# A change to a kernel

A Trainium2 kernel in raw Bass. Each change is traced through the code before it is run; then its result is given, and at the end why.

## The inputs

From the reference program:

~~~python
D_MODEL = 1024
BATCH = 1
SEQ = 512
DEPTH = 1
CHUNK = 64
EPS = 1e-6
FOX_HEADS = 8
FOX_DH = 64
Q_BLOCK = 128
GDN_HEADS = 4
GDN_DK = 128
GDN_DV = 128
CONV_W = 4
PEER_HEADS = 8
N_KEYS = 128
N_EXPERTS = N_KEYS * N_KEYS
PEER_DQ = 256
PEER_TOPK = 16
PEER_BLOCK = 128
FOX_W = FOX_HEADS * FOX_DH
GDN_KW = GDN_HEADS * GDN_DK
GDN_VW = GDN_HEADS * GDN_DV
SPLITS = (FOX_W, FOX_W, FOX_W, FOX_HEADS, GDN_KW, GDN_KW, GDN_VW, GDN_VW, GDN_HEADS, GDN_HEADS, D_MODEL, D_MODEL)
IN_W = sum(SPLITS)
kernel_name = "hybrid_fox_gdn_peer_block"
_drawn_inputs = setup_inputs
def setup_inputs(seed: int = 0) -> dict:
    key = jax.random.key(seed)
    ks = jax.random.split(key, 24)
    f32 = jnp.float32
    D = D_MODEL
    def nrm(k, shape, scale):
        return jax.random.normal(k, shape, f32) * scale
    def gain(k, shape):
        return 1.0 + 0.01 * jax.random.normal(k, shape, f32)
    dt = jnp.exp(jax.random.uniform(ks[9], (DEPTH, GDN_HEADS), f32, math.log(1e-3), math.log(0.1)))
    return {
        "x": nrm(ks[0], (BATCH, SEQ, D), 1.0),
        "c": nrm(ks[1], (BATCH, D), 1.0),
        "w_ada": nrm(ks[2], (DEPTH, D, 6 * D), 0.5 * D ** -0.5),
        "b_ada": nrm(ks[3], (DEPTH, 6 * D), 0.02),
        "g_pre_mix": gain(ks[4], (DEPTH, D)),
        "g_post_mix": gain(ks[5], (DEPTH, D)),
        "w_in": nrm(ks[6], (DEPTH, D, IN_W), D ** -0.5),
        "b_fgate": 3.0 + 0.1 * jax.random.normal(ks[7], (DEPTH, FOX_HEADS), f32),
        "fox_w_o": nrm(ks[8], (DEPTH, FOX_W, D), FOX_W ** -0.5),
        "conv_w": nrm(ks[10], (DEPTH, CONV_W, 2 * GDN_KW + GDN_VW), CONV_W ** -0.5),
        "a_log": jnp.log(jax.random.uniform(ks[11], (DEPTH, GDN_HEADS), f32, 1.0, 16.0)),
        "dt_bias": dt + jnp.log(-jnp.expm1(-dt)),
        "gdn_norm_w": gain(ks[12], (DEPTH, GDN_DV)),
        "gdn_w_o": nrm(ks[13], (DEPTH, GDN_VW, D), GDN_VW ** -0.5),
        "b_branch_gate": nrm(ks[14], (DEPTH, 2, D), 0.02),
        "w_out": nrm(ks[15], (DEPTH, D, D), D ** -0.5),
        "g_pre_ffn": gain(ks[16], (DEPTH, D)),
        "g_post_ffn": gain(ks[17], (DEPTH, D)),
        "peer_w_query": nrm(ks[18], (DEPTH, D, PEER_HEADS * PEER_DQ), D ** -0.5),
        "peer_keys1": nrm(ks[19], (DEPTH, N_KEYS, PEER_DQ // 2), (PEER_DQ // 2) ** -0.5),
        "peer_keys2": nrm(ks[20], (DEPTH, N_KEYS, PEER_DQ // 2), (PEER_DQ // 2) ** -0.5),
        "peer_u": nrm(ks[21], (DEPTH, N_EXPERTS, D), D ** -0.5),
        "peer_v": nrm(ks[22], (DEPTH, N_EXPERTS, D), D ** -0.5),
    }
def setup_inputs(seed=0):
    import zlib
    import numpy as np
    out = dict(_drawn_inputs(seed))
    spreads = {}
    factors = {'g_pre_mix': 2.699,
     'g_post_mix': 3.088,
     'gdn_norm_w': 3.849,
     'b_branch_gate': 3.715,
     'g_post_ffn': 8.0}
    for name, (base, spread) in spreads.items():
        noise = np.random.default_rng([zlib.crc32(name.encode()), seed]).standard_normal(out[name].shape)
        drawn = base * np.exp(spread * noise) if base else spread * noise
        out[name] = __import__('jax').numpy.asarray(drawn.astype(out[name].dtype))
    for name, factor in factors.items():
        out[name] = (out[name] * factor).astype(out[name].dtype)
    return out
~~~

## The kernel

This version passes the check below. Parts that the changes do not touch are left out, as marked.

~~~python
from contextlib import ExitStack
import numpy as np
import concourse.bass as bass
from concourse import mybir
P = 128
D = 1024
KD = D // P
S = 512
NT = S // P
HS = S // 2
HT = NT // 2
FH, FDH = 8, 64
GH = 4
CH = 64
CONV = 4
PH = 8
NK = 128
TOPK = 16
EPS = 1e-6
# ... lines 20 to 25 left out
NDG = 4
LAG = (2, 2)
# ... lines 28 to 34 stand in the diff
N_F = 12
N_MIX = 3 * KD
N_ROW = 4 * KD
N_OUT = KD
N_Q = 16
W_COL = 0
W_CONV = W_COL + N_COL
W_GZ = W_CONV + N_CONV
W_F = W_GZ + N_GZ
W_ROW = W_F + N_F
# ... lines 45 to 58 left out
def deltanet_stages(u):
# ... lines 60 to 64 left out
        for n in (2 * g, 2 * g + 1):
            out += [(("ws", n), 0.9), (("os", n), 1.8)]
# ... lines 67 to 73 stand in the diff
def last_stages(u):
    out = [(("onorm", u), 1.8)]
# ... lines 76 to 88 stand in the diff
    return sum(added_by_pe(m) for m in range(n))
PE_FIRST = count_pe(NEXP)
# ... lines 91 to 97 left out
def build_order():
    order = []
# ... lines 100 to 106 stand in the diff
    cut = [stage for stage, _ in last].index(("sc", 0, 0)) + 1
    now(last[:cut])
# ... lines 109 to 142 left out
}
def jobs_of(stage):
# ... lines 145 to 150 stand in the diff
        out += [("PT", u, n - 2)] if 2 <= n < FH * HT + 2 else []
        return out + ([("O", u, (n - 3) // HT)] if n >= 3 and (n - 3) % HT == 0 else [])
# ... lines 153 to 156 left out
    if name == "out":
        u, half, c = a
# ... lines 159 to 165 left out
def psum_jobs(order):
    table, used, turn = {}, [0] * 8, 0
    for item in order:
        if item[0] != "pe":
            continue
        for job in jobs_of(item[1:]):
# ... lines 172 to 176 left out
            used[bank] += 1
# ... lines 178 to 185 stand in the diff
    with ctx:
        def sb(name, shape, dt=F32):
            return ctx.enter_context(nc.sbuf_tensor(name, shape, dt))
        def sem(name):
            return ctx.enter_context(nc.semaphore(name))
        ident = sb("ident", [P, P])
        ones = sb("ones", [P, P])
# ... lines 193 to 197 left out
        eps = sb("eps", [P, 1])
# ... lines 199 to 206 stand in the diff
        scale1 = sb("scale1", [P, KD])
        shift1 = sb("shift1", [P, KD])
        stat = sb("stat", [P, 56])
# ... lines 210 to 212 left out
        X = sb("X", [P, NT, D])
        mods = sb("mods", [P, 4, D])
        H2 = sb("H2", [P, NT, D])
# ... lines 216 to 218 left out
        kaug = sb("kaug", [P, FH, S])
        qaug = sb("qaug", [P, FH, HS])
        Vr = sb("Vr", [P, NT, S])
        gT = sb("gT", [P, N_CONV, HS])
        gzT = sb("gzT", [P, GH, HS])
        OT = sb("OT", [P, NT, HS])
        OBT = sb("OBT", [P, GH, HS])
        scores0 = sb("scores0", [P, HEADS, 2 * NK])
        FT = sb("FT", [P, 4, S])
        St = sb("St", [P, S])
        diag = sb("diag", [P, NDG, P])
        work = sb("work", [P, 2, 2 * NK])
# ... lines 231 to 238 left out
        dots = [sb(f"dots{p}", [P, TOPK]) for p in range(2)]
        acts = [sb(f"acts{p}", [P, TOPK]) for p in range(2)]
# ... lines 241 to 249 left out
        high = X[:, HT:NT, :].rearrange("p a (b t) -> p (a b) t", t=HS)
        Z, T1, T2, T3, T4 = (high[:, n, :] for n in range(5))
# ... lines 252 to 264 stand in the diff
            [kaug[:, t, :] for t in range(FH)] + [Vr[:, t, :] for t in range(NT)]
            + [qaug[:, 2 * t:2 * t + 2, :].rearrange("p a b -> p (a b)") for t in range(4)]
# ... lines 267 to 276 left out
        def bank(job):
            return PS[:, jobs[job][0], :]
# ... lines 279 to 284 left out
        x_landed = sem("x_landed")
        x2_landed = sem("x2_landed")
# ... lines 287 to 289 left out
        small_landed = sem("small_landed")
        aug_landed = sem("aug_landed")
        out_landed = sem("out_landed")
        pool_chain = sem("pool_chain")
        consts_ready = sem("consts_ready")
# ... lines 295 to 305 stand in the diff
        rows_ready = sem("rows_ready")
        cum_ready = sem("cum_ready")
# ... lines 308 to 322 left out
        ob_ready = sem("ob_ready")
# ... lines 324 to 329 stand in the diff
        top_ready = sem("top_ready")
        gate_ready = sem("gate_ready")
        dot_ready = sem("dot_ready")
        gelu_ready = sem("gelu_ready")
# ... lines 334 to 346 left out
        def wait_full(eng, job):
            eng.wait_ge(full[jobs[job][0]], jobs[job][1])
        def wait_free(eng, job):
            eng.wait_ge(free[jobs[job][0]], jobs[job][1])
        def frees(ins, job):
            ins.then_inc(free[jobs[job][0]], 1)
        def bcast(ap, n):
            return ap.unsqueeze(2).to_broadcast([ap.shape[0], ap.shape[1], n])
        def heads(ap):
            return ap.rearrange("p (h m) -> p h m", h=GH)
        def mid(ap, n):
            return ap.unsqueeze(1).to_broadcast([ap.shape[0], n, ap.shape[1]])
# ... lines 359 to 375 left out
        def _(sp):
# ... lines 377 to 390 left out
            sp.dma_start(hT[:, :, :], x_cols[1]).then_inc(xc_landed, 16)
# ... lines 392 to 398 left out
            for i in range(NT):
                sp.wait_ge(fin_ready, i + 1)
                sp.dma_start(out[i], X[:, i, :]).then_inc(out_landed, 16)
            sp.wait_ge(out_landed, 16 * NT)
        @block.gpsimd
        def _(pool):
            n_chain = [0]
            def link(ins):
# ... lines 407 to 412 stand in the diff
            pool.dma_start(convw[:, :, :], conv_cols).then_inc(small_landed, 16)
            link(pool.memset(small_b[:, :], 0.0))
# ... lines 415 to 426 stand in the diff
            link(pool.affine_select(out=blk, in_=blk, compare_op=ALU.is_ge, fill=0.0,
                                    base=0, pattern=[[-CH, P // CH], [0, CH]], channel_multiplier=1))
            link(pool.affine_select(out=near[:, :], in_=ones[:, :], compare_op=ALU.is_gt, fill=0.0,
                                    base=0, pattern=[[1, P]], channel_multiplier=-1))
            blk = near[:, :].rearrange("p (b i) -> p b i", i=16)
            link(pool.affine_select(out=blk, in_=blk, compare_op=ALU.is_ge, fill=0.0,
                                    base=0, pattern=[[-16, P // 16], [0, 16]], channel_multiplier=1))
# ... lines 434 to 445 left out
            pool.wait_ge(small_landed, 7 * 16)
            win = wsm_in.rearrange("p (k m) -> p k m", k=KD)
            link(pool.tensor_copy(wsm[:, :, 0:8], win[:, :, 0:8]))
# ... lines 449 to 454 stand in the diff
                    in_offset=bass.IndirectOffsetOnAxis(ap=idx_sb[p][:, k:k + 1], axis=0),
# ... lines 456 to 462 left out
            for n in range(NEXP + V_BEHIND):
                if n < NEXP:
# ... lines 465 to 467 left out
                    if n >= U_SLOTS[0]:
                        pool.wait_ge(dot_ready, n + 1 - U_SLOTS[0])
# ... lines 470 to 488 left out
            with pool.Fori(1, HEADS // 2) as b:
                for p in range(2):
                    head = b * 2 + (HEADS + p)
                    pool.wait_ge(idx_ready, head + 1)
                    pool.sem_inc(seen_pool, 1)
                    for k in range(0, TOPK, 2):
                        pool.wait_ge(dot_ready, head * TOPK + (k + 2 - U_SLOTS[1]))
                        pool.sem_inc(seen_pool, 1)
# ... lines 497 to 499 left out
                        pool.sem_inc(seen_pool, 1)
# ... lines 501 to 503 left out
        def _(act):
            n_chain = [0]
            def link(ins):
                n_chain[0] += 1
                ins.then_inc(act_chain, 1)
# ... lines 509 to 518 stand in the diff
                    act.activation(sq[:, k, :], hT[:, k, :], ACT.Square).then_inc(sq_ready, 1)
            def norm(u):
# ... lines 521 to 523 left out
                act.wait_ge(mod_cols, 2)
                for k in range(KD):
                    act.wait_ge(root_ready, KD * u + k + 1)
                    act.activation(hT[:, k, :], hT[:, k, :], ACT.Identity, bias=shift1[:, k:k + 1],
                                   scale=scale1[:, k:k + 1]).then_inc(h_ready, 1)
            def conv_silu_of(u, c):
                act.wait_ge(conv_ready, N_CONV * u + c + 1)
# ... lines 531 to 566 left out
                def stage(u, c):
                    wait_full(act, (which, u, c))
                    ps = bank((which, u, c))
                    span = cols(u)
                    act.mul(dst[0:FDH, 2 * c, span], ps[0:FDH, 0:HS], scale)
                    frees(act.mul(dst[0:FDH, 2 * c + 1, span], ps[FDH:P, 0:HS], scale), (which, u, c))
                return stage
            def fv(u, c):
                wait_full(act, ("fv", u, c))
# ... lines 576 to 597 stand in the diff
                      ("cols", u))
# ... lines 599 to 602 left out
            def att(u, n):
                if n < FH * HT:
                    act.wait_ge(smax_ready, FH * HT * u + n + 1)
# ... lines 606 to 627 left out
                def stage(g):
                    for job, name in pairs:
                        wait_full(act, (job, g))
                        frees(act.copy(dn[g // HT][name], bank((job, g))), (job, g))
# ... lines 632 to 644 left out
            def onorm(u):
                for j in range(2):
                    wait_full(act, ("oss", u, j))
                    frees(act.activation(dn[u][("u", "w")[j]], bank(("oss", u, j)), ACT.Sqrt, bias=eps[:, 0:1],
                                         scale=1.0 / P), ("oss", u, j))
            def gated(which, n):
# ... lines 651 to 665 stand in the diff
                                        accum_out=stat[:, 8 + 2 * t + half:9 + 2 * t + half]))
                link(act.activation(stat[:, 16 + t:17 + t], stat[:, 8 + 2 * t:9 + 2 * t], ACT.Identity,
# ... lines 668 to 677 stand in the diff
                    wait_full(act, ("h2T", t, half))
                    frees(act.copy(hT[:, 4 * half:4 * half + 4, i * P:(i + 1) * P],
# ... lines 680 to 687 left out
            def gate_exp(n, p):
                act.wait_ge(top_ready, n + 1)
                act.activation(gate[p][:, 0:TOPK], tops[p][:, :], ACT.Exp, bias=gate[p][:, TOPK:TOPK + 1],
                               accum_out=gate[p][:, TOPK + 1:TOPK + 2]).then_inc(gate_ready, 1)
# ... lines 692 to 697 stand in the diff
                act.mul(PS[:, BANK_Y + 1, :], nothing, 0.0).then_inc(y_zero, 1)
            def keep(t, static):
                if static:
                    act.wait_ge(y_whole, t + 1)
                    row = H2[:, t, :]
                else:
                    act.wait_ge(e_free, (t + 1) * (PH * TOPK) + LATER)
                    act.sem_inc(seen_act, 1)
                    row = H2[:, bass.ds(t, 1), :].rearrange("p a b -> p (a b)")
                act.copy(row[:, 0:S], PS[:, BANK_Y, :])
                act.copy(row[:, S:D], PS[:, BANK_Y + 1, :]).then_inc(y_out, 1)
                act.wait_ge(y_out, t + 1)
                if not static:
                    act.sem_inc(seen_act, 1)
            def root(t, static):
                if t if static else True:
                    act.wait_ge(fss_ready, t)
                if not static:
                    act.sem_inc(seen_act, 1)
                row = H2[:, t, :] if static else H2[:, bass.ds(t, 1), :].rearrange("p a b -> p (a b)")
                act.activation(flat[:, 0:D], row, ACT.Square, accum_out=stat[:, 32:33]).then_inc(fsq_ready, 1)
                act.wait_ge(fsq_ready, t + 1)
                if not static:
                    act.sem_inc(seen_act, 1)
                elif t:
                    act.wait_ge(fin_ready, t)
                act.activation(stat[:, 36:37], stat[:, 32:33], ACT.Sqrt, bias=eps[:, 0:1],
                               scale=1.0 / D).then_inc(fss_ready, 1)
            def sums(t):
                if t:
                    keep(t - 1, True)
# ... lines 729 to 748 stand in the diff
            for t in range(HT):
# ... lines 750 to 762 left out
        def _(dve):
            n_chain = [0]
            def link(ins):
# ... lines 766 to 807 stand in the diff
                dve.tensor_tensor_scan(CF[0:FH, :], scan_a[0:FH, :], T2[0:FH, :], carry[:, 0:1] if u else 0.0,
                                       ALU.mult, ALU.add).then_inc(cum_ready, 1)
                dve.wait_ge(cum_ready, 3 * u + 1)
# ... lines 811 to 818 stand in the diff
                link(dve.scalar_tensor_tensor(out=T2[a0:a1, :], in0=Z[a0:a1, :], scalar=0.0, in1=T1[a0:a1, :],
                                              op0=ALU.max, op1=ALU.add))
                link(dve.tensor_scalar(T2[a0:a1, :], T2[a0:a1, :], small_b[a0:a1, 2:3], -1.0, ALU.mult, ALU.mult))
                dve.tensor_tensor_scan(T3[a0:a1, :], scan_a[a0:a1, :], T2[a0:a1, :], 0.0, ALU.mult,
                                       ALU.add).then_inc(g_ready, 1)
                dve.wait_ge(g_ready, 2 * u + 1)
                g3 = T3[a0:a1, :].rearrange("p (n i) -> p n i", i=CH)
# ... lines 826 to 831 stand in the diff
            def conv(u, c):
                wait_free(dve, ("conv", u, c))
# ... lines 834 to 853 left out
                    dve.tensor_reduce(stat[:, n % 2:n % 2 + 1], bank(("S", u, n))[:, 0:w], AX.X, ALU.max,
                                      negate=True).then_inc(smax_ready, 1)
# ... lines 856 to 913 left out
                def stage(g):
                    t = dn[g // HT][name]
                    wait_full(dve, (job, g))
                    frees(dve.tensor_tensor(out=t, in0=bank((job, g)), in1=t, op=ALU.add), (job, g))
                    wait_free(dve, (job, g))
# ... lines 919 to 944 left out
            def onorm(u):
                for j in range(2):
# ... lines 947 to 952 left out
                    dve.tensor_tensor(out=o, in0=o, in1=gzT[:, 2 * j:2 * j + 2, :].rearrange("p a t -> p (a t)"),
                                      op=ALU.mult).then_inc(ob_ready, 2)
            def yab(u, c):
                wait_full(dve, ("yab", u, c))
                wait_free(dve, ("ga", u, c))
                wait_free(dve, ("gb", u, c))
                if c or u:
                    dve.wait_ge(mix_ready, KD * u + c)
                frees(dve.tensor_tensor(out=FT[:, 1, :], in0=bank(("yab", u, c)), in1=FT[:, 0, :], op=ALU.mult),
                      ("yab", u, c))
                wait_free(dve, ("yab", u, c))
# ... lines 964 to 987 stand in the diff
                dve.wait_ge(h2_ready, t + 1)
# ... lines 989 to 1077 left out
            def finish(t, at_t):
                dve.wait_ge(fss_ready, t + 1)
                chain(dve.reciprocal(stat[:, 44:45], stat[:, 36:37]))
                chain(dve.scalar_tensor_tensor(out=at_t(H2), in0=at_t(H2), scalar=stat[:, 44:45],
                                               in1=mods[:, 3, :], op0=ALU.mult, op1=ALU.mult))
# ... lines 1083 to 1094 stand in the diff
            for j in range(N_Q // 2):
# ... lines 1096 to 1119 left out
        def _(pe):
            n_w = [0]
            def weights(n, u=0):
                use = n_w[0]
                assert USES[use] == n and (use >= N_W) == (u == 1)
                n_w[0] += 1
                pe.wait_ge(w_landed[use % RING], 16 * (use // RING + 1))
                return ring[:, use % RING, :, :]
            def past(ins, first):
                if first and n_w[0] > 1:
                    ins.then_inc(w_used, 1)
            def begin(job):
                b, n = jobs[job]
                if n > 1:
                    pe.wait_ge(free[b], n - 1)
# ... lines 1135 to 1164 stand in the diff
                    ins = pe.matmul(ps[0:68, 0:HS], wsm[:, k, :], hT[:, k, :], start=(k == 0), stop=(k == KD - 1))
                done(ins, ("small", u))
# ... lines 1167 to 1172 left out
                def stage(u, c):
                    w = weights(base(c), u)
                    ps = begin((name, u, c))
                    done(project(w, ps[:, 0:HS], hT), (name, u, c))
# ... lines 1177 to 1190 left out
            def cols(u):
                pe.wait_ge(rows_ready, 3 * (u + 1))
                ps = begin(("cols", u))
                for i in range(HT):
                    ins = pe.transpose(ps[:, i * P:(i + 1) * P], R[:, i * P:(i + 1) * P], ident[:, :])
# ... lines 1196 to 1202 stand in the diff
                if n < FH * HT:
# ... lines 1204 to 1209 left out
                if 2 <= n < FH * HT + 2:
                    t = HT * u + unit(n - 2)[1]
                    pe.wait_ge(pn_ready, FH * HT * u + n - 1)
# ... lines 1213 to 1372 left out
            def x1(u, i):
                t = HT * u + i
                pe.wait_ge(h2_ready, t + 1)
                for half in range(2):
                    ps = begin(("h2T", t, half))
                    for k in range(4):
                        ins = pe.transpose(ps[:, k * P:(k + 1) * P],
                                           H2[:, t, half * S + k * P:half * S + (k + 1) * P], ident[:, :])
                    done(ins, ("h2T", t, half))
# ... lines 1382 to 1406 left out
            def expert(h, k):
# ... lines 1408 to 1415 left out
                if h % PH == PH - 1 and k == TOPK - 1:
                    pe.wait_ge(vec_used, n + 1 - count_pe(n + 1))
                    for half in range(2):
                        ins = pe.matmul(PS[:, BANK_Y + half, :], ident[:, :],
                                        vec_sum[h // PH][:, half * S:(half + 1) * S],
# ... lines 1421 to 1427 stand in the diff
                ("pe", "att"): att, ("pe", "spread"): spread, ("pe", "kv"): kv_, ("pe", "kk"): kk_,
# ... lines 1429 to 1437 left out
            with pe.Fori(HT, NT) as t:
                pe.wait_ge(y_zero, t + 1)
                pe.sem_inc(seen_pe, 1)
# ... lines 1441 to 1449 left out
def kernel(x, c, w_ada, b_ada, g_pre_mix, g_post_mix, w_in, b_fgate, fox_w_o, conv_w, a_log, dt_bias,
# ... lines 1451 to 1458 left out
    def cols(v):
        return np.asarray(v).reshape(-1, P).T
    wi = np.asarray(w_in)[0]
    cut = np.cumsum([0, 512, 512, 512, FH, 512, 512, 512, 512, GH, GH, D, D])
    fq, fk, fv, f, gq, gk, gv, gz, beta, decay, ga, gb = (wi[:, a:b] for a, b in zip(cut[:-1], cut[1:]))
    ada = np.asarray(w_ada)[0]
    mix = np.stack([tiles(ga), tiles(gb), np.concatenate([tiles(fox_w_o[0]), tiles(gdn_w_o[0])], axis=2)], axis=1)
    w_tiles = np.concatenate([
        tiles(ada[:, 0:2 * D]), tiles(gq), tiles(gk), tiles(gv), tiles(gz), tiles(fq), tiles(fk), tiles(fv),
        tiles(ada[:, 2 * D:6 * D]), mix.reshape(3 * KD, P, D), tiles(w_out[0]), tiles(peer_w_query[0])], axis=0)
    small = np.concatenate([f, beta, decay], axis=1).reshape(KD, P, 16).transpose(1, 0, 2).reshape(P, KD * 16)
    bias = np.asarray(b_ada)[0]
    arrays = {
        "x_rows": np.asarray(x)[0].reshape(NT, P, D).transpose(1, 0, 2),
        "x_cols": np.asarray(x)[0].T.reshape(KD, P, 2, HS).transpose(2, 1, 0, 3),
        "c_cols": cols(c),
# ... lines 1475 to 1484 stand in the diff
        "peer_v": np.asarray(peer_v)[0],
# ... lines 1486 to 1493 left out
    hybrid_block(nc, out=out, **args)
    return run(nc, [fed], core_ids=[0]).results[0]["out_x"].reshape(1, S, D)
~~~

## The check

Each version is built for the chip and then run in the instruction-level simulator with its race detector on. The run must end, and the outputs must be finite and agree with the reference within bounds. A version can fail by a data race, a semaphore race, a deadlock, NaN or inf, wrong values, a read of memory that it has not written, or a refusal by the build. The simulator fills memory that was never written with NaN and refuses most reads of bytes that still belong to an earlier tile.

## Change 1, to the kernel above

~~~diff
--- before.py
+++ after.py
@@ -28,7 +28,7 @@
 PE_LAG = 3
 HEADS = HT * PH
 NEXP = HEADS * TOPK
-VEC_K = (1, 3, 5, 7, 9, 11, 13, 15)
+VEC_K = (1, 3, 6, 9, 11, 14)
 N_COL = 2 * KD
 N_CONV = 12
 N_GZ = 4
@@ -67,7 +67,9 @@
     return out
 def first_stages(u):
     out = [(("norm", u), 3.4), (("small", u), 3.4)]
-    out += [(("conv", u, c), 3.4) for c in range(N_CONV)] + [(("gz", u, c), 3.4) for c in range(N_GZ)]
+    convs = [(("conv", u, c), 3.4) for c in range(N_CONV)]
+    out += convs[0:2] + [(("small1", u), 0.0)] + convs[2:4] + [(("small2", u), 0.0)] + convs[4:]
+    out += [(("gz", u, c), 3.4) for c in range(N_GZ)]
     out += [(("unit", u, j), 0.9) for j in range(4)]
     out += [((w, u, c), 3.4) for w in ("fq", "fk", "fv") for c in range(4)]
     return out + [(("cols", u), 0.2)]
@@ -76,13 +78,15 @@
     for c in range(KD):
         out += [(("ga", u, c), 3.4), (("gb", u, c), 3.4), (("yab", u, c), 3.4)]
     out += [(("out", u, half, c), 3.4) for half in range(2) for c in range(4)]
+    for step in ("mixed", "added", "squared", "modulated"):
+        out += [((step, u, i), 2.5) for i in range(HT)]
     out += [(("x1", u, i), 0.5) for i in range(HT)]
     out += [(("qy", u, 0), 6.8)]
     for j in range(N_Q // 2):
         out += ([(("qy", u, j + 1), 6.8)] if j + 1 < N_Q // 2 else []) + [(("sc", u, j), 1.8)]
     return out
 def mod_stages():
-    return [x for m in range(N_ROW // 4) for x in ((("mod", m), 2.0), (("modx", m), 0.9))]
+    return [(("row", c), 6.8) for c in range(N_ROW // 4)]
 def added_by_pe(n):
     return n % TOPK not in VEC_K
 def count_pe(n):
@@ -100,7 +104,7 @@
     def now(stages):
         for stage, _ in stages:
             order.extend([("pe",) + stage, ("post",) + stage])
-    now([(("ada_col",), 0)])
+    now([(("ada_col", c), 0) for c in range(N_COL // 4)])
     now(first_stages(0))
     now(woven(woven(attention_stages(0), deltanet_stages(0)), mod_stages()))
     last = last_stages(0)
@@ -145,6 +149,8 @@
     name, *a = stage
     if name == "norm":
         return [("xsq", *a)]
+    if name in ("small1", "small2", "mixed", "added", "squared", "modulated"):
+        return []
     if name == "att":
         u, n = a
         out = [("S", u, n)] if n < FH * HT else []
@@ -178,8 +184,8 @@
             assert job not in table
             table[job] = (bank, used[bank])
     return table
-def hybrid_block(nc, x_rows, x_cols, c_cols, w_tiles, w_small, b_small, ada_cols, gains_cols,
-                 conv_cols, keys_t, peer_u, peer_v, out):
+def hybrid_block(nc, x_rows, x_cols, c_cols, w_tiles, w_small, b_small, ada_cols, ada_rows, gains_cols,
+                 gain_rows, conv_cols, keys_t, peer_u, peer_v, out):
     order = build_order()
     jobs = psum_jobs(order)
     ctx = ExitStack()
@@ -199,8 +205,9 @@
         scan_a = sb("scan_a", [68, HS])
         silu_c = sb("silu_c", [P, KD])
         small_b = sb("small_b", [P, 4])
-        bcol = sb("bcol", [P, N_COL + N_ROW])
-        gcols = sb("gcols", [P, 6 * KD + 1])
+        bcol = sb("bcol", [P, N_COL])
+        gcols = sb("gcols", [P, 3 * KD + 1])
+        mcol = sb("mcol", [P, N_COL])
         convw = sb("convw", [P, N_CONV, CONV])
         tails = sb("tails", [P, N_CONV, CONV - 1])
         keys = sb("keys", [P, 2, NK])
@@ -252,13 +259,13 @@
         CF = T3
         wsm = X[:, HT:NT, :].rearrange("p a d -> p (a d)")[:, 5 * HS:5 * HS + KD * 68].rearrange(
             "p (k m) -> p k m", k=KD)
-        wsm_in = FT[:, 3, 0:KD * 16]
+        wsm_in = OT[:, 0, 0:KD * 16]
         sq = FT[:, :, :].rearrange("p a (b t) -> p (a b) t", b=2)
         flat = FT[:, :, :].rearrange("p a t -> p (a t)")
         pads = [flat[:, n * 260:n * 260 + HS + CONV - 1] for n in range(2)]
         mixT = qaug[:, :, :]
-        mod_diag = work[:, :, :].rearrange("p a b -> p (a b)")
-        mod_col = stat[:, 48:52]
+        silu_cb = Vr[:, HT:NT, :].rearrange("p a (k m) -> p (a k) m", m=P)
+        grow = scores0[:, 0:12, :].rearrange("p (a b) k -> p a (b k)", a=3)
         vec_sum = (H2[:, NT - 1, :], scores0[:, 0:4, :].rearrange("p a b -> p (a b)"))
         space = (
             [tile[:, t * S:(t + 1) * S] for tile in own for t in range(2)],
@@ -295,11 +302,14 @@
         act_chain = sem("act_chain")
         dve_chain = sem("dve_chain")
         silu_ready = sem("silu_ready")
-        mod_diag_ready = sem("mod_diag_ready")
+        silub_ready = sem("silub_ready")
+        base_ready = sem("base_ready")
+        rows_landed = sem("rows_landed")
         sq_ready = sem("sq_ready")
         mod_cols = sem("mod_cols")
         root_ready = sem("root_ready")
         h_ready = sem("h_ready")
+        abs_ready = sem("abs_ready")
         ln_ready = sem("ln_ready")
         g_ready = sem("g_ready")
         gexp_ready = sem("gexp_ready")
@@ -324,6 +334,7 @@
         sig_used = sem("sig_used")
         mix_ready = sem("mix_ready")
         mroot_ready = sem("mroot_ready")
+        xroot_ready = sem("xroot_ready")
         x1_ready = sem("x1_ready")
         h2_ready = sem("h2_ready")
         idx_ready = sem("idx_ready")
@@ -407,6 +418,12 @@
                 n_chain[0] += 1
                 ins.then_inc(pool_chain, 1)
                 pool.wait_ge(pool_chain, n_chain[0])
+            link(pool.memset(ones[:, :], 1.0))
+            link(pool.memset(ident[:, :], 0.0))
+            link(pool.affine_select(out=ident[:, :], in_=ident[:, :], compare_op=ALU.not_equal, fill=1.0,
+                                    base=0, pattern=[[-1, P]], channel_multiplier=1))
+            link(pool.memset(eps[:, :], EPS))
+            pool.sem_inc(base_ready, 1)
             pool.dma_start(wsm_in, w_small).then_inc(small_landed, 16)
             pool.dma_start(bcol[:, :], ada_cols).then_inc(small_landed, 16)
             pool.dma_start(gcols[:, :], gains_cols).then_inc(small_landed, 16)
@@ -415,12 +432,6 @@
             pool.dma_start(small_b[0:FH, 0:1], b_small[0:FH, :]).then_inc(small_landed, 16)
             pool.dma_start(small_b[64:64 + GH, 0:1], b_small[FH:FH + GH, :]).then_inc(small_landed, 16)
             pool.dma_start(small_b[64:64 + GH, 1:2], b_small[FH + GH:FH + 2 * GH, :]).then_inc(small_landed, 16)
-            pool.dma_start(X[:, 0:HT, :], x_rows[:, 0:HT, :]).then_inc(x_landed, 16)
-            link(pool.memset(ones[:, :], 1.0))
-            link(pool.memset(eps[:, :], EPS))
-            link(pool.memset(ident[:, :], 0.0))
-            link(pool.affine_select(out=ident[:, :], in_=ident[:, :], compare_op=ALU.not_equal, fill=1.0,
-                                    base=0, pattern=[[-1, P]], channel_multiplier=1))
             link(pool.affine_select(out=causal[:, :], in_=ones[:, :], compare_op=ALU.is_ge, fill=0.0,
                                     base=0, pattern=[[1, P]], channel_multiplier=-1))
             blk = causal[:, :].rearrange("p (b i) -> p b i", i=CH)
@@ -449,6 +460,10 @@
             link(pool.tensor_copy(wsm[:, :, 32:36], win[:, :, 8:12]))
             link(pool.tensor_copy(wsm[:, :, 64:68], win[:, :, 12:16]))
             pool.sem_inc(consts_ready, 1)
+            pool.dma_start(mods[:, :, :].rearrange("p a b -> p (a b)"),
+                           ada_rows.partition_broadcast(P)).then_inc(rows_landed, 16)
+            pool.dma_start(grow.rearrange("p a b -> p (a b)"), gain_rows.partition_broadcast(P)).then_inc(rows_landed, 16)
+            pool.dma_start(X[:, 0:HT, :], x_rows[:, 0:HT, :]).then_inc(x_landed, 16)
             def gather(table, p, k, slot, landed):
                 pool.indirect_dma_start(
                     out=slot, out_offset=None, in_=table,
@@ -509,10 +524,11 @@
                 act.wait_ge(act_chain, n_chain[0])
             act.wait_ge(c_landed, 16)
             act.activation(silu_c[:, :], silu_c[:, :], ACT.Silu).then_inc(silu_ready, 1)
-            act.wait_ge(consts_ready, 1)
-            def modx(m):
-                wait_full(act, ("modx", m))
-                frees(act.copy(mods[:, m // 2, (m % 2) * S:(m % 2 + 1) * S], bank(("modx", m))), ("modx", m))
+            act.wait_ge(silu_ready, 1)
+            act.wait_ge(base_ready, 1)
+            for k in range(KD):
+                ins = act.mul(silu_cb[:, k, :], ones[:, :], silu_c[:, k:k + 1])
+            ins.then_inc(silub_ready, 1)
             def squares(u):
                 act.wait_ge(xc_landed, 16 * (u + 1))
                 for k in range(KD):
@@ -576,22 +592,21 @@
                 frees(act.copy(Vr[:, HT * u:HT * u + HT, c * P:(c + 1) * P],
                                bank(("fv", u, c))[:, 0:HS].rearrange("p (i m) -> p i m", i=HT)), ("fv", u, c))
             def small(u):
-                wait_free(act, ("small", u))
-                link(act.activation(T1[0:68, :], Z[0:68, :], ACT.Abs))
+                act.wait_ge(abs_ready, u + 1)
                 link(act.activation(T1[0:68, :], T1[0:68, :], ACT.Exp, scale=-1.0))
-                link(act.activation(T1[0:68, :], T1[0:68, :], ACT.Ln, bias=ones[0:68, 0:1]))
                 link(act.activation(T2[32:32 + GH, :], Z[32:32 + GH, :], ACT.Exp, scale=-1.0))
                 if not u:
                     link(act.activation(small_b[64:64 + GH, 2:3], small_b[64:64 + GH, 1:2], ACT.Exp))
+                link(act.activation(T1[0:68, :], T1[0:68, :], ACT.Ln, bias=ones[0:68, 0:1]))
                 act.sem_inc(ln_ready, 1)
-                act.wait_ge(cum_ready, 3 * (u + 1))
-                for h in range(FH):
-                    act.dma_start(qaug[64:65, h, :], CF[h:h + 1, :]).then_inc(aug_landed, 16)
-                    act.dma_start(kaug[65:66, h, HS * u:HS * (u + 1)], CF[32 + h:33 + h, :]).then_inc(aug_landed, 16)
+            def small2(u):
                 act.wait_ge(g_ready, 2 * (u + 1))
                 act.activation(T4[32:32 + GH, :], T3[64:64 + GH, :], ACT.Exp).then_inc(gexp_ready, 1)
                 act.copy(R[0:GH, :], T3[64:64 + GH, :]).then_inc(rows_ready, 1)
                 act.activation(R[96:96 + GH, :], T4[64:64 + GH, :], ACT.Exp, scale=-1.0).then_inc(rows_ready, 1)
+                act.wait_ge(cum_ready, 3 * (u + 1))
+                act.dma_start(qaug[64:65, :, :], CF[0:FH, :]).then_inc(aug_landed, 16)
+                act.dma_start(kaug[65:66, :, HS * u:HS * (u + 1)], CF[32:32 + FH, :]).then_inc(aug_landed, 16)
             def cols(u):
                 wait_full(act, ("cols", u))
                 frees(act.copy(rcols[:, :, :], bank(("cols", u))[:, 0:HT * P].rearrange("p (i m) -> p i m", i=HT)),
@@ -651,15 +666,15 @@
                 def stage(u, c):
                     if c >= 1 and n == 0:
                         act.wait_ge(sig_used, KD * u + c)
+                    if u and c == 1 and n == 0:
+                        act.wait_ge(ob_ready, GH * (u + 1))
+                        act.dma_start(X[:, HT:NT, :], x_rows[:, HT:NT, :]).then_inc(x2_landed, 16)
                     wait_full(act, (which, u, c))
                     frees(act.activation(FT[:, 0, n * HS:(n + 1) * HS], bank((which, u, c))[:, 0:HS], ACT.Sigmoid,
                                          bias=gcols[:, KD * (n + 1) + c:KD * (n + 1) + c + 1]), (which, u, c))
                 return stage
-            def x1(u, i):
+            def mixed(u, i):
                 t = HT * u + i
-                if i == 0 and u:
-                    act.wait_ge(ob_ready, GH * (u + 1))
-                    act.dma_start(X[:, HT:NT, :], x_rows[:, HT:NT, :]).then_inc(x2_landed, 16)
                 for half in range(2):
                     wait_full(act, ("mix", t, half))
                     link(act.activation(FT[:, 0, :], bank(("mix", t, half)), ACT.Square,
@@ -668,10 +683,12 @@
                                     bias=stat[:, 9 + 2 * t:10 + 2 * t]))
                 act.activation(stat[:, 20 + t:21 + t], stat[:, 16 + t:17 + t], ACT.Sqrt, bias=eps[:, 0:1],
                                scale=1.0 / D).then_inc(mroot_ready, 1)
+            def squared(u, i):
+                t = HT * u + i
                 act.wait_ge(x1_ready, t + 1)
                 link(act.activation(flat[:, 0:D], X[:, t, :], ACT.Square, accum_out=stat[:, 24 + t:25 + t]))
                 act.activation(stat[:, 28 + t:29 + t], stat[:, 24 + t:25 + t], ACT.Sqrt, bias=eps[:, 0:1],
-                               scale=1.0 / D).then_inc(mroot_ready, 1)
+                               scale=1.0 / D).then_inc(xroot_ready, 1)
             def h2_turned(u, i):
                 t = HT * u + i
                 for half in range(2):
@@ -692,6 +709,11 @@
             def gelu(head, p, k):
                 act.wait_ge(dot_ready, head * TOPK + (k + 1))
                 act.activation(acts[p][:, k:k + 1], dots[p][:, k:k + 1], ACT.Gelu).then_inc(gelu_ready, 1)
+            def gelu_pair(h, k):
+                if k % 2:
+                    act.wait_ge(dot_ready, h * TOPK + k + 1)
+                    act.activation(acts[h % 2][:, k - 1:k + 1], dots[h % 2][:, k - 1:k + 1],
+                                   ACT.Gelu).then_inc(gelu_ready, 2)
             def clear():
                 nothing = ones[:, 0:1].to_broadcast([P, S])
                 act.mul(PS[:, BANK_Y, :], nothing, 0.0)
@@ -729,20 +751,19 @@
                 clear()
             follow({
                 ("post", "norm"): norm, ("pe", "norm"): squares, ("post", "conv"): conv, ("post", "gz"): gz,
-                ("post", "modx"): modx,
                 ("post", "unit"): unit_root, ("post", "fq"): pair_rows("fq", qaug, lambda u: slice(0, HS), FDH ** -0.5),
                 ("post", "fk"): pair_rows("fk", kaug, lambda u: slice(HS * u, HS * (u + 1)), 1.0),
-                ("post", "fv"): fv, ("post", "small"): small, ("post", "cols"): cols, ("post", "att"): att,
+                ("post", "fv"): fv, ("post", "small"): small, ("post", "small2"): small2, ("post", "cols"): cols, ("post", "att"): att,
                 ("post", "spread"): spread, ("post", "kv"): kv_, ("post", "turn"): evac(("D", "DD"), ("E", "E")),
                 ("post", "sq2"): evac(("D2", "A"), ("N2", "B")), ("post", "sq4"): evac(("D4", "DD"), ("N4", "N")),
                 ("post", "sq8"): evac(("D8", "A")), ("post", "wmq"): evac(("W", "B"), ("M", "DD")),
                 ("post", "m2"): evac(("M2", "A")), ("post", "tt"): evac(("TT", "ET")),
                 ("post", "uw"): evac(("u", "u"), ("wT", "w")), ("post", "os"): os_, ("post", "onorm"): onorm,
-                ("post", "ga"): gated("ga", 0), ("post", "gb"): gated("gb", 1), ("pe", "x1"): x1,
+                ("post", "ga"): gated("ga", 0), ("post", "gb"): gated("gb", 1), ("post", "mixed"): mixed, ("post", "squared"): squared,
                 ("post", "x1"): h2_turned, ("post", "qy"): qy, ("post", "sc"): sc,
                 "sums": sums, "choose_all": lambda h: gate_exp(h, h % 2),
                 "choose": lambda h, part: gate_exp(h, h % 2) if part == 3 else None,
-                "expert": lambda h, k: gelu(h, h % 2, k),
+                "expert": gelu_pair,
             })
             keep(HT - 1, True)
             clear()
@@ -766,42 +787,46 @@
                 n_chain[0] += 1
                 ins.then_inc(dve_chain, 1)
                 dve.wait_ge(dve_chain, n_chain[0])
-            dve.wait_ge(consts_ready, 1)
-            def ada_col():
-                job = ("ada_col",)
-                wait_full(dve, job)
-                dve.wait_ge(small_landed, 7 * 16)
-                dve.tensor_tensor(out=shift1[:, :], in0=bank(job)[:, 0:KD], in1=bcol[:, 0:KD],
-                                  op=ALU.add).then_inc(mod_cols, 1)
-                frees(dve.tensor_tensor(out=scale1[:, :], in0=bank(job)[:, KD:2 * KD], in1=bcol[:, KD:2 * KD],
-                                        op=ALU.add), job)
-                wait_free(dve, job)
-                dve.scalar_tensor_tensor(out=scale1[:, :], in0=scale1[:, :], scalar=1.0, in1=gcols[:, 0:KD],
-                                         op0=ALU.add, op1=ALU.mult).then_inc(mod_cols, 1)
-            def mod(m):
-                q = m // 2
-                wait_full(dve, ("mod", m))
-                frees(dve.tensor_tensor(out=mod_col, in0=bank(("mod", m))[:, 0:4],
-                                        in1=bcol[:, N_COL + 4 * m:N_COL + 4 * m + 4], op=ALU.add), ("mod", m))
-                wait_free(dve, ("mod", m))
+            dve.wait_ge(base_ready, 1)
+            def ada_col(c):
+                wait_full(dve, ("ada_col", c))
+                for j in range(4):
+                    ins = dve.scalar_tensor_tensor(out=diag[:, j, :], in0=bank(("ada_col", c))[:, j * P:(j + 1) * P],
+                                                   scalar=1.0, in1=ident[:, :], op0=ALU.mult, op1=ALU.mult,
+                                                   accum_out=mcol[:, 4 * c + j:4 * c + j + 1])
+                frees(ins, ("ada_col", c))
+                wait_free(dve, ("ada_col", c))
+                if 4 * (c + 1) == N_COL:
+                    dve.wait_ge(small_landed, 7 * 16)
+                    link(dve.tensor_tensor(out=mcol[:, :], in0=mcol[:, :], in1=bcol[:, :], op=ALU.add))
+                    dve.tensor_copy(shift1[:, :], mcol[:, 0:KD]).then_inc(mod_cols, 1)
+                    dve.scalar_tensor_tensor(out=scale1[:, :], in0=mcol[:, KD:2 * KD], scalar=1.0, in1=gcols[:, 0:KD],
+                                             op0=ALU.add, op1=ALU.mult).then_inc(mod_cols, 1)
+            def row(c):
+                if c == 0:
+                    dve.wait_ge(rows_landed, 32)
+                wait_full(dve, ("row", c))
+                q, hs = c // 2, slice((c % 2) * S, (c % 2 + 1) * S)
+                m = mods[:, q, hs]
+                frees(dve.tensor_tensor(out=m, in0=bank(("row", c)), in1=m, op=ALU.add), ("row", c))
+                wait_free(dve, ("row", c))
                 if q != 1:
-                    g0 = 3 * KD + 1 + (q + 1) // 2 * KD + 4 * (m % 2)
-                    link(dve.scalar_tensor_tensor(out=mod_col, in0=mod_col, scalar=(1.0 if q == 2 else 0.0),
-                                                  in1=gcols[:, g0:g0 + 4], op0=ALU.add, op1=ALU.mult))
-                if m:
-                    wait_full(dve, ("modx", m - 1))
-                dve.tensor_tensor(out=heads(mod_diag), in0=mid(ident[:, :], 4), in1=bcast(mod_col, P),
-                                  op=ALU.mult).then_inc(mod_diag_ready, 1)
-                dve.wait_ge(mod_diag_ready, m + 1)
+                    link(dve.scalar_tensor_tensor(out=m, in0=m, scalar=(1.0 if q == 2 else 0.0),
+                                                  in1=grow[:, (q + 1) // 2, hs], op0=ALU.add, op1=ALU.mult))
             def norm(u):
                 wait_free(dve, ("xsq", u))
                 link(dve.reciprocal(T1, T1))
                 for k in range(KD):
                     dve.tensor_tensor(out=hT[:, k, :], in0=hT[:, k, :], in1=T1, op=ALU.mult).then_inc(root_ready, 1)
             def small(u):
+                dve.wait_ge(consts_ready, 1)
                 wait_full(dve, ("small", u))
                 frees(dve.tensor_scalar(Z[0:68, :], bank(("small", u))[0:68, 0:HS], small_b[0:68, 0:1], None,
                                         ALU.add), ("small", u))
+                wait_free(dve, ("small", u))
+                dve.scalar_tensor_tensor(out=T1[0:68, :], in0=Z[0:68, :], scalar=-1.0, in1=Z[0:68, :], op0=ALU.mult,
+                                         op1=ALU.max).then_inc(abs_ready, 1)
+            def small1(u):
                 dve.wait_ge(ln_ready, u + 1)
                 link(dve.tensor_scalar(T2[0:FH, :], Z[0:FH, :], 0.0, None, ALU.min))
                 link(dve.tensor_tensor(out=T2[0:FH, :], in0=T2[0:FH, :], in1=T1[0:FH, :], op=ALU.subtract))
@@ -811,8 +836,6 @@
                 if not u:
                     link(dve.tensor_copy(carry[:, :], CF[0:FH, HS - 1:HS]))
                 dve.tensor_scalar(CF[32:32 + FH, :], CF[0:FH, :], -1.0, None, ALU.mult).then_inc(cum_ready, 1)
-                dve.memset(qaug[64:66, :, :], 1.0)
-                dve.memset(kaug[64:66, :, HS * u:HS * (u + 1)], 1.0).then_inc(cum_ready, 1)
                 link(dve.tensor_scalar(T2[32:32 + GH, :], T2[32:32 + GH, :], 1.0, None, ALU.add))
                 link(dve.reciprocal(R[32:32 + GH, :], T2[32:32 + GH, :]))
                 a0, a1 = 64, 64 + GH
@@ -826,6 +849,10 @@
                 dve.tensor_tensor(out=T4[a0:a1, :].rearrange("p (n i) -> p n i", i=CH), in0=g3,
                                   in1=g3[:, :, CH - 1:CH].to_broadcast([GH, HS // CH, CH]),
                                   op=ALU.subtract).then_inc(g_ready, 1)
+            def small2(u):
+                if not u:
+                    dve.memset(kaug[64:66, :, :], 1.0)
+                dve.memset(qaug[64:66, :, :], 1.0).then_inc(cum_ready, 1)
                 dve.wait_ge(gexp_ready, u + 1)
                 dve.tensor_tensor(out=R[64:64 + GH, :], in0=R[32:32 + GH, :], in1=T4[32:32 + GH, :],
                                   op=ALU.mult).then_inc(rows_ready, 1)
@@ -964,24 +991,26 @@
                 dve.sem_inc(sig_used, 1)
                 dve.tensor_tensor(out=mixT[:, c, :], in0=FT[:, 1, 0:HS], in1=FT[:, 1, HS:S],
                                   op=ALU.add).then_inc(mix_ready, 1)
-            def x1(u, i):
+            def added(u, i):
                 t = HT * u + i
                 dve.wait_ge(mix_ready, KD * (u + 1))
-                if not t:
-                    wait_free(dve, ("modx", N_ROW // 4 - 1))
-                dve.wait_ge(mroot_ready, 2 * t + 1)
-                link(dve.reciprocal(stat[:, 40:41], stat[:, 20 + t:21 + t]))
+                dve.wait_ge(mroot_ready, t + 1)
+                r = stat[:, 40 + t:41 + t]
+                link(dve.reciprocal(r, stat[:, 20 + t:21 + t]))
                 for half in range(2):
                     hs = slice(half * S, (half + 1) * S)
-                    frees(dve.scalar_tensor_tensor(out=H2[:, t, hs], in0=bank(("mix", t, half)), scalar=stat[:, 40:41],
+                    frees(dve.scalar_tensor_tensor(out=H2[:, t, hs], in0=bank(("mix", t, half)), scalar=r,
                                                    in1=mods[:, 0, hs], op0=ALU.mult, op1=ALU.mult), ("mix", t, half))
                 wait_free(dve, ("mix", t, 0))
                 wait_free(dve, ("mix", t, 1))
                 dve.wait_ge(x2_landed if u else x_landed, 16)
                 dve.tensor_tensor(out=X[:, t, :], in0=X[:, t, :], in1=H2[:, t, :], op=ALU.add).then_inc(x1_ready, 1)
-                dve.wait_ge(mroot_ready, 2 * t + 2)
-                link(dve.reciprocal(stat[:, 41:42], stat[:, 28 + t:29 + t]))
-                link(dve.scalar_tensor_tensor(out=H2[:, t, :], in0=X[:, t, :], scalar=stat[:, 41:42], in1=mods[:, 2, :],
+            def modulated(u, i):
+                t = HT * u + i
+                dve.wait_ge(xroot_ready, t + 1)
+                r = stat[:, 16 + t:17 + t]
+                link(dve.reciprocal(r, stat[:, 28 + t:29 + t]))
+                link(dve.scalar_tensor_tensor(out=H2[:, t, :], in0=X[:, t, :], scalar=r, in1=mods[:, 2, :],
                                               op0=ALU.mult, op1=ALU.mult))
                 dve.tensor_tensor(out=H2[:, t, :], in0=H2[:, t, :], in1=mods[:, 1, :],
                                   op=ALU.add).then_inc(h2_ready, 1)
@@ -1083,12 +1112,13 @@
                 dve.tensor_tensor(out=at_t(X), in0=at_t(X), in1=at_t(H2), op=ALU.add).then_inc(fin_ready, 1)
                 dve.drain()
             follow({
-                ("post", "ada_col"): ada_col, ("post", "mod"): mod, ("post", "norm"): norm, ("post", "small"): small,
+                ("post", "ada_col"): ada_col, ("post", "row"): row, ("post", "norm"): norm, ("post", "small"): small,
+                ("post", "small1"): small1, ("post", "small2"): small2,
                 ("post", "conv"): conv, ("post", "unit"): unit_norm, ("post", "att"): att, ("post", "spread"): spread,
                 ("post", "kv"): kv_, ("post", "kk"): kk_, ("post", "sq4"): add_to("Y1", "Y"),
                 ("post", "sq8"): add_to("Y2", "Y"), ("post", "inv"): add_to("Y3", "Y"), ("post", "wmq"): wmq,
                 ("post", "c"): add_to("C", "C"), ("post", "ws"): ws, ("post", "os"): os_, ("post", "onorm"): onorm,
-                ("post", "yab"): yab, ("pe", "x1"): x1,
+                ("post", "yab"): yab, ("post", "added"): added, ("post", "modulated"): modulated,
                 "choose_all": choose_all, "choose": choose_first,
                 "gates": lambda h: gates(h, h % 2), "expert": expert,
             })
@@ -1135,30 +1165,28 @@
                 return PS[:, b, :]
             def done(ins, job):
                 ins.then_inc(full[jobs[job][0]], 1)
-            def columns(ps, base, n):
-                for c in range(n):
-                    w = weights(base + c)
-                    for k in range(KD):
-                        ins = pe.matmul(ps[:, c:c + 1], w[:, k, :], silu_c[:, k:k + 1], start=(k == 0),
-                                        stop=(k == KD - 1))
-                        past(ins, k == 0)
-                return ins
-            def ada_col():
-                pe.wait_ge(silu_ready, 1)
-                done(columns(begin(("ada_col",)), W_COL, N_COL), ("ada_col",))
-            def mod(m):
-                done(columns(begin(("mod", m)), W_ROW + 4 * m, 4), ("mod", m))
-            def modx(m):
-                pe.wait_ge(mod_diag_ready, m + 1)
-                done(pe.matmul(begin(("modx", m)), ones[:, :], mod_diag, start=True, stop=True), ("modx", m))
+            def modulation(name, base):
+                def stage(c):
+                    if name == "ada_col" and c == 0:
+                        pe.wait_ge(silub_ready, 1)
+                    ps = begin((name, c))
+                    for j in range(4):
+                        w = weights(base + 4 * c + j)
+                        for k in range(KD):
+                            ins = pe.matmul(ps[:, j * P:(j + 1) * P], silu_cb[:, k, :], w[:, k, :],
+                                            start=(k == 0), stop=(k == KD - 1))
+                            past(ins, k == 0)
+                    done(ins, (name, c))
+                return stage
             def norm(u):
-                pe.wait_ge(consts_ready, 1)
+                pe.wait_ge(base_ready, 1)
                 ps = begin(("xsq", u))
                 for k in range(KD):
                     pe.wait_ge(sq_ready, KD * u + k + 1)
                     ins = pe.matmul(ps[:, 0:HS], ones[:, :], sq[:, k, :], start=(k == 0), stop=(k == KD - 1))
                 done(ins, ("xsq", u))
             def small(u):
+                pe.wait_ge(consts_ready, 1)
                 ps = begin(("small", u))
                 for k in range(KD):
                     pe.wait_ge(h_ready, KD * u + k + 1)
@@ -1196,7 +1224,7 @@
                 done(ins, ("cols", u))
             def att(u, n):
                 if n == 0:
-                    pe.wait_ge(aug_landed, 2 * FH * 16 * (u + 1))
+                    pe.wait_ge(aug_landed, 2 * 16 * (u + 1))
                     for c in range(4):
                         for which in ("fq", "fk", "fv"):
                             wait_free(pe, (which, u, c))
@@ -1421,7 +1449,8 @@
                                         start=False, stop=False, skip_group_check=True)
                     ins.then_inc(y_whole, 1)
             follow({
-                ("pe", "ada_col"): ada_col, ("pe", "mod"): mod, ("pe", "modx"): modx, ("pe", "norm"): norm, ("pe", "small"): small,
+                ("pe", "ada_col"): modulation("ada_col", W_COL), ("pe", "row"): modulation("row", W_ROW),
+                ("pe", "norm"): norm, ("pe", "small"): small,
                 ("pe", "conv"): projection("conv", lambda c: W_CONV + c), ("pe", "gz"): projection("gz", lambda c: W_GZ + c),
                 ("pe", "unit"): unit_norm, ("pe", "fq"): projection("fq", lambda c: W_F + c),
                 ("pe", "fk"): projection("fk", lambda c: W_F + 4 + c), ("pe", "fv"): fv, ("pe", "cols"): cols,
@@ -1475,10 +1504,11 @@
         "w_tiles": w_tiles,
         "w_small": small,
         "b_small": np.concatenate([np.asarray(b_fgate)[0], np.asarray(dt_bias)[0], np.asarray(a_log)[0]]).reshape(-1, 1),
-        "ada_cols": cols(bias),
+        "ada_cols": cols(bias[0:2 * D]),
+        "ada_rows": bias[2 * D:6 * D],
         "gains_cols": np.concatenate([cols(g_pre_mix), cols(np.asarray(b_branch_gate)[0, 0]),
-                                      cols(np.asarray(b_branch_gate)[0, 1]), cols(gdn_norm_w),
-                                      cols(g_post_mix), cols(g_pre_ffn), cols(g_post_ffn)], axis=1),
+                                      cols(np.asarray(b_branch_gate)[0, 1]), cols(gdn_norm_w)], axis=1),
+        "gain_rows": np.concatenate([np.asarray(g_post_mix)[0], np.asarray(g_pre_ffn)[0], np.asarray(g_post_ffn)[0]]),
         "conv_cols": np.asarray(conv_w)[0].T.reshape(N_CONV, P, CONV).transpose(1, 0, 2),
         "keys_t": np.stack([np.asarray(peer_keys1)[0].T, np.asarray(peer_keys2)[0].T], axis=1),
         "peer_u": np.asarray(peer_u)[0],
~~~

### Trace

1. The diff, hunk by hunk.
- `VEC_K`: eight entries become six.
- `first_stages`: `small1` and `small2` are placed among the convs. `last_stages`: `mixed`, `added`, `squared`, `modulated`, each i=0,1. `mod_stages`: eight `row` stages. `ada_col` becomes four jobs.
- `jobs_of`: the jobless stages return [].
- Buffers: `bcol` 16, `gcols` 25, `mcol` 16 columns; `wsm_in` in `OT`; `silu_cb` over `Vr[:, 2:4]`; `grow` over `scores0[:, 0:12]`.
- Semaphores: `base_ready`, `silub_ready`, `rows_landed`, `abs_ready`, `xroot_ready` come; `mod_diag_ready` goes.
- Pool: base constants come first, broadcast loads of `mods` and `grow` and the load of `X[:, 0:HT]` after `consts_ready`.
- ACT: `silu_cb`, a split `small`, two aug DMAs, an earlier X reload, `mixed`/`squared`, `gelu_pair`.
- DVE: `ada_col`, `row`, `small`/`small1`/`small2`, `added`/`modulated`.
- PE: `modulation`, moved waits, the `aug_landed` count. Host: `ada_rows`, `gain_rows`.

2. Space and views. `bcol` shrinks by 128 bytes, `gcols` by 96, and `mcol` adds 64, so the total falls. `grow` is 12·256 = 3072 = 3·1024 words. `silu_cb` is 2·4 blocks of 128, which is KD = 8.

3. Modulation arithmetic. `pe.matmul(ps[:, j*P:(j+1)*P], silu_cb[:, k, :], w[:, k, :], ...)` has all 128 stationary columns equal to silu(c), so every output row holds the same 128 products. Four groups share a bank. Does the `start` of j=1 harm j=0? Group 0 has ended, and the Trainium skill's PSUM page says `first_mm` clears bits, not data. The closed group keeps its values.

4. `ada_col` on DVE multiplies by `ident` and accumulates, leaving entry p of block j in `mcol[p, 4c+j]`. `diag` only takes the unused product. The operands are one PSUM and one SBUF tensor, within the one-PSUM-input limit. `wait_free` follows the last accumulation of each c. At c=3, `wait_ge(small_landed, 7 * 16)` covers `bcol` and `gcols`; seven DMAs are listed. `link` precedes the reads for `shift1` and `scale1`, giving `mod_cols` = 2, which ACT awaits.

5. Weight order. `assert USES[use] == n` could break. Old columns used W_COL..+15, then 4m+c for m=0..7; new ones use base+4c+j in the same sequence. Attention and deltanet stages show no weight use, so weaving does not reorder row tiles. `past` still fires at each k==0.

6. Early waits. DVE and ACT no longer wait for `consts_ready` at their start. `silu_cb` needs `ones` and `silu_c`: `act.wait_ge(silu_ready, 1)` and `act.wait_ge(base_ready, 1)` stand before it. PE norm reads `ones` after `base_ready`. PE small reads `wsm` after `consts_ready`. ACT small reads `small_b` after `abs_ready`, which DVE posts after its own `consts_ready` wait. Every printed constant read has its wait.

7. `row`. At c=0 `wait_ge(rows_landed, 32)` needs both broadcasts whole. c=0 adds into `mods[:, 0, 0:512]`, c=3 into `mods[:, 1, 512:1024]`, c=7 into `mods[:, 3, 512:1024]`. The gain index (q+1)//2 is 0, 1, 2 for q = 0, 2, 3, as `gain_rows` is concatenated. `wait_free` orders the add before the multiply.

8. Could `grow` be overwritten by scores? Scores of u=0 follow `modulated` → `h2_ready` → PE `x1`, all after DVE's last `row`. `silu_cb` dies when ACT `fv(1)` writes `Vr[:, 2:4]`; that waits for a PE job issued after all rows, and the skill's TensorE page has matmuls complete in program order. Whether the left-out `dn` views touch `scores0` is not printed.

9. Split small. DVE writes Z, waits free, then T1 = max(-z, z), and posts `abs_ready` u+1. ACT performs Exp, Exp, at u=0 also the Exp of `small_b`, and Ln with links, then `ln_ready`. `small1` posts `cum_ready` twice and `g_ready` twice; `small2` posts the third `cum_ready` before waiting for `gexp_ready`. ACT `small2` waits for `g_ready`, posts `gexp_ready`, then waits for `cum_ready` 3(u+1). No cycle arises. `rows_ready` still gains three per u. The left-out conv body now runs while T2..T4 live; its printed scratch, `pads`, lies in FT.

10. Augmented rows. `kaug[64:66, :, :]` is set whole at u=0, so row 64 holds ones for both halves; the u=1 DMA fills row 65's second half. Keys of u=0 must survive to u=1, so nothing may reuse `kaug` between. `qaug` is reset each time because `mixT` overwrites it. Two DMAs per u give 32, then 64, as PE waits. Does [1, 8, 256] from [8, 256] move the right words? Both name 2048 words in h-major order, and partitions come from dim 0 on each side. Whether the builder accepts the differing rank, the Trainium skill does not say; no printed line refuses it.

11. X reload at ga c=1, u=1. It overwrites Z..T4 and `wsm`. `ob_ready` ≥ 8 comes from DVE `onorm(1)`, after the projections. CF's DMA reads ended before PE attention by `aug_landed`. DVE `added` waits for `x2_landed`.

12. Tail. ACT `mixed` t posts `mroot_ready` t+1 after both linked bank reads; DVE then reads the same banks, so no ACT/DVE clash. `added` posts `x1_ready`, `squared` posts `xroot_ready`, `modulated` waits t+1. For t=0..3 the columns 40..43 and 16..19 do not collide with printed 44; column 16+t was last read by ACT before `mroot_ready`.

13. `gelu_pair`. At k=1 it waits for dot 2 and adds 2; at k=15 of head 15 it reaches 256, the old total. An even expert's Gelu now needs the next dot. Would DVE wait before issuing it? `LAG = (2, 2)` points to consumption two experts behind, but the body is left out.

14. `VEC_K`. k=15 now belongs to PE; `n+1-count_pe(n+1)` gives 48 at expert 127 (16·8 − 80). That formula and `PE_FIRST` follow the list; slot and diag waits are left out.

15. Weighing. No printed line produces a fault. The riskiest new access is the two wide aug DMAs, ordered by `cum_ready` 3(u+1) and `aug_landed` 32(u+1). What remains is build acceptance of their shapes and the unseen expert waits; a pass is forecast.

Verdict before the run: it passes the check (chance of passing: 73 in 100).

### Result

The version passed the check.

## Why change 1 passed

A near version failed with a data race:

~~~text
RaceCondition: Single-core race (core 0)
WRITE(FT) without proper synchronization with prior op WRITE(FT) that updates small_landed to 16, but this WRITE only waited on small_landed >= 0. The prior op is SDMA packets on SWDGE queue 0 (qPoolDynamic) engines 0,1,2,3,4,5,6,7,8,9,10,11,12,13,14,15 (#0 on engine 0).
Prior Instruction I-222 :  PL DMACopy out=[dt.float32@FT_set+1536:[[2048, 128], [1, 128]]] in=[dt.float32@in_w_small_set:[[128, 128], [1, 128]]] queue=qPoolDynamic mode=Copy oob_is_err=True cce_op=AluOpType.bypass single_packet=False ant_dge_precooked=False  update:S[small_landed]+=16
[cut]
~~~

From that version to this one:

~~~diff
--- before.py
+++ after.py
@@ -260,5 +260,5 @@
         wsm = X[:, HT:NT, :].rearrange("p a d -> p (a d)")[:, 5 * HS:5 * HS + KD * 68].rearrange(
             "p (k m) -> p k m", k=KD)
-        wsm_in = FT[:, 3, 0:KD * 16]
+        wsm_in = OT[:, 0, 0:KD * 16]
         sq = FT[:, :, :].rearrange("p a (b t) -> p (a b) t", b=2)
         flat = FT[:, :, :].rearrange("p a t -> p (a t)")
~~~

The easiest place to break was ACT's start-up. The kernel before the change had `act.wait_ge(consts_ready, 1)` right after the Silu of `silu_c`, before any write to `FT`. Pool posts `consts_ready` only after `pool.wait_ge(small_landed, 7 * 16)` and the linked copies from `wsm_in` into `wsm`, so ACT's `squares`, which write `sq` over `FT`, came after the small weights had landed and been copied.

The change replaces that wait with `base_ready`, which Pool posts before it even issues `pool.dma_start(wsm_in, w_small)`. In the near version `wsm_in` was `FT[:, 3, 0:KD * 16]`, the first 128 words of `sq[:, 6, :]`. Its message names that DMA: `in_w_small_set`, output `FT_set+1536`, which is 3·512. The other write to `FT` had waited on `small_landed >= 0`; it is cut off, and likely is the Square of k=6.

`wsm_in = OT[:, 0, 0:KD * 16]` removes the overlap. PE and DVE `small` still wait for `consts_ready` before attention, the likely next user of `OT`; the writers of `OT` are left out. The rule that two unordered writes to the same bytes are a race comes from the message; the missing wait is in the code.

The trace in hindsight. Step 6 decided most, since it saw that ACT and DVE no longer wait for `consts_ready` at their start and traced the constants. It checked only reads, though: step 1 lists `wsm_in` in `OT`, and no later step asks what the early `squares` would overwrite, so the pass was reached without closing the real risk. Step 15 names the aug DMAs as riskiest instead. The result settles for the build and simulator the differing DMA ranks of step 10, and shows no fault from the unseen `dn` views of step 8 or the expert waits of steps 13 and 14, all of which rested on left-out lines. The chip was not run.

To carry over. When an early wait on a late "all constants ready" semaphore is weakened, list every buffer that the engine writes afterwards and check whether a load still in flight is staged in the same bytes, not only whether its reads are covered.
